# A change to a kernel

A Trainium2 kernel in raw Bass. Each change is traced through the code before it is run; then its result is given, and at the end why.

## The inputs

From the reference program:

~~~python
D_MODEL = 2048
BATCH = 1
SEQ = 512
DEPTH = 1
PLE_DIM = 256
ATT_HEADS = 16
ATT_HD = 64
ATT_W = ATT_HEADS * ATT_HD
ROT_DIM = ATT_HD // 4
ROPE_THETA = 500000.0
DILATION_CFG = ((128, 1), (512, 4), (2048, 16))
HG_HEADS = 8
HG_DK = 128
HG_DV = 128
HG_W = HG_HEADS * HG_DV
HG_F = HG_HEADS * HG_DK
HG_CHUNK = 64
MIX_W = ATT_W + HG_W
SPLITS = (ATT_W, ATT_W, ATT_W, ATT_W,
          HG_F, HG_F, HG_F, HG_W, HG_W)
IN_W = sum(SPLITS)
SPLIT_IDX = [int(i) for i in np.cumsum(SPLITS)[:-1]]
EPS = 1e-6
NEG = -1e30
DEPTH_2 = 2
HEAD_DIM = 128
RET_HEADS = 6
RET_W = RET_HEADS * HEAD_DIM
RET_CHUNK = 128
DIFF_HEADS = 4
DIFF_QK = HEAD_DIM // 2
DIFF_W = DIFF_HEADS * HEAD_DIM
Q_BLOCK = 128
LRU_W = 768
LRU_BLOCKS = 8
LRU_BW = LRU_W // LRU_BLOCKS
CONV_W = 4
LRU_C = 8.0
D_MIX = RET_W + DIFF_W + LRU_W
SPLIT_SIZES = (RET_W, RET_W, RET_W, RET_W,
               DIFF_W, DIFF_W, DIFF_W, DIFF_W,
               LRU_W, LRU_W)
D_IN = sum(SPLIT_SIZES)
def setup_inputs(seed=0):
    out = dict(first_inputs(seed))
    for name, value in second_inputs(seed + 1).items():
        if name != "x":
            out[name + "_2"] = value
    return out
def setup_inputs(seed=0):
    import zlib
    import numpy as np
    out = dict(_drawn_inputs(seed))
    spreads = {}
    factors = {'lb_fwd': 8.0,
     'lb_bwd': 8.0,
     'diff_lambda_k1_2': 2.853,
     'diff_subln_g_2': 3.597,
     'lru_ba_2': 64.0,
     'lru_bx_2': 63.673,
     'lru_conv_b_2': 3.939}
    for name, (base, spread) in spreads.items():
        noise = np.random.default_rng([zlib.crc32(name.encode()), seed]).standard_normal(out[name].shape)
        drawn = base * np.exp(spread * noise) if base else spread * noise
        out[name] = __import__('jax').numpy.asarray(drawn.astype(out[name].dtype))
    for name, factor in factors.items():
        out[name] = (out[name] * factor).astype(out[name].dtype)
    return out
~~~

## The kernel

This version passes the check below. Parts that the changes do not touch are left out, as marked.

~~~python
from contextlib import ExitStack
import numpy as np
import concourse.bass as bass
from concourse import mybir
F32 = mybir.dt.float32
F32R = mybir.dt.float32r
U8 = mybir.dt.uint8
I32 = mybir.dt.int32
ACT = mybir.ActivationFunctionType
ALU = mybir.AluOpType
AX = mybir.AxisListType
P = 128
S = 512
D = 2048
KT = D // P
EPS = 1e-6
NEG = -1e30
ROWS = 36
E_ROW = 16
X_ROW = 14
PRIMED = 1
POOL_LAST = 10
GATE_MIN = -42.0
# ... lines 24 to 29 left out
LAYERS = 2
RET_HEADS, DIF_HEADS, LRU_TILES = 6, 4, 6
LRU_BW = 96
T_PP, T_HGG, T_HG, T_ATT, T_OUT, T_PG, T_L2 = 0, 2, 10, 42, 74, 90, 106
R_LX, R_RET, R_DIF, R_LG, R_OUT, PER_LAYER = 0, 6, 30, 46, 52, 68
NT = T_L2 + LAYERS * PER_LAYER
G_PRE, G_POST, G_PLE, G_HG, LBF, LBB = 0, 16, 32, 48, 49, 65
PAR1 = 81
G2_PRE, G2_POST, G2_SUB, CONV_W, CONV_B, BA, BX, LAM = 0, 16, 32, 33, 57, 63, 69, 75
PAR2 = 81
C_INV, C_EPS, C_LAM = 0, 3, 4
CST = 8
# ... lines 42 to 50 left out
class Tile:
    def __init__(self, c, *terms):
        self.c, self.terms = c, terms
    def plus(self, n):
        return Tile(self.c + n, *self.terms)
    def times(self, k, add=0):
        v = self.c * k + add
        for m, i in self.terms:
            v = i * (m * k) + v
        return v
    def pair(self):
        v = self.c // 2
        for m, i in self.terms:
            v = i * (m // 2) + v
        return v
    @property
    def odd(self):
        return self.c % 2
def build(nc, wt, xT, pT, pos1, pos2, par1, par2, dlam, gw, cst, idn, masks, bias, dec, cmask, out):
    ctx = ExitStack()
    with ctx:
        sems = {}
        def sb(name, shape, dt=F32):
            return ctx.enter_context(nc.sbuf_tensor(name, shape, dt))
        def sem(name):
            if name not in sems:
                sems[name] = ctx.enter_context(nc.semaphore(name))
            return sems[name]
# ... lines 79 to 83 left out
        UH = sb("u_high", [P, KT, S], F32R)
        UL = sb("u_low", [P, KT, S], F32R)
        MIX = sb("mixed", [P, KT, S])
        W = sb("work", [P, ROWS, S])
# ... lines 88 to 91 left out
        ONES = sb("ones", [P, P])
        IDN = sb("identity", [P, P])
        PR1 = sb("params_1", [P, PAR1])
        PR2 = sb("params_2", [P, LAYERS, PAR2])
        LB = sb("lower_bounds", [P, 4, 8])
        DL = sb("lambda_vectors", [P, LAYERS * 4, 64])
        CS = sb("constants", [P, CST])
        SM = sb("small", [P, 64])
        PRIME = sb("prime", [1, len(REUSE_SIGNALS) + 1])
        Z = [ctx.enter_context(nc.psum_tensor(f"z{i}", [P, S], F32)) for i in range(2)]
        SC = [ctx.enter_context(nc.psum_tensor(f"scores{i}", [P, S], F32)) for i in range(2)]
        TP = [ctx.enter_context(nc.psum_tensor(f"turned{i}", [P, S], F32)) for i in range(2)]
        OB = ctx.enter_context(nc.psum_tensor("o_bank", [P, S], F32))
        VB = ctx.enter_context(nc.psum_tensor("v_bank", [P, S], F32))
        def row(r, n=1):
            return W[:, r, :] if n == 1 else W[:, r:r + n, :]
# ... lines 108 to 110 left out
        H = 0
        E = E_ROW
        SQ0, SQ1, ACC, RSTD = 32, 33, 34, 35
        ANG, COS, SIN = {1: 8, 2: 29, 3: 29}, {1: 12, 2: 33, 3: 33}, {1: 13, 2: 34, 3: 34}
        FB, FF, Q, VT, QB, KF, QF, KB, TT, HVN, AT = 0, 1, 2, 3, 4, 5, 6, 7, 8, 10, 11
# ... lines 116 to 134 left out
        ROOT = TP[1]
# ... lines 136 to 140 left out
        def _(sp):
# ... lines 142 to 158 left out
            for count, a, b in ((2, 10, 12), (4, 12, 14), (5, 14, 15), (6, 15, 16)):
                sp.wait_ge(sem("h_last"), count)
                sp.dma_start(out[a:b].rearrange("m p t -> p m t"), W[:, H + a:H + b, :]).then_inc(sem("last_stored"), 16)
        @block.gpsimd
        def _(pool):
# ... lines 164 to 178 left out
            def add_residual(tiles):
                pool.wait_ge(sem("x0_loaded"), 16)
                pool.wait_ge(sem("h_loaded"), LAYERS * 64 + 64)
                with pool.Fori(0, tiles // 2) as i:
                    for s in range(2):
                        pool.wait_ge(sem("tile_scaled"), i * 2 + s + 1)
                        m = i * 2 + s
                        pool.tensor_tensor(W[:, m, :], W[:, m, :], MIX[:, m, :], ALU.add).then_inc(sem("h_new"), 1)
# ... lines 187 to 209 left out
        def _(pe):
            def quarter(t, q, gen=None, spare=None, behind=2):
                bank = Z[t.odd] if spare is None else spare
                if q == 0 and spare is None:
                    if t.c in (T_HGG, T_HGG + 1) and not t.terms:
                        pe.wait_ge(sem("e_out"), 16)
                    else:
                        pe.wait_ge(sem("z_free"), t.times(1, 1 - T_HGG - behind))
# ... lines 218 to 224 left out
                mm.then_inc(sem("w_free"), 1)
            def three_tiles(t, gen):
                pe.wait_ge(sem("z_free"), t.times(1, -T_HGG))
                for q in range(4):
# ... lines 229 to 238 left out
                    mm.then_inc(sem("w_free"), 3)
            def pair_step(t, k, gen, block=1):
                q = k // 4
                if k == 0:
                    pe.wait_ge(sem("z_free"), t.times(1, -T_HGG if block == 1 else -T_HGG - 1))
# ... lines 244 to 246 left out
                c = slice((k - 4 * q) * P, (k - 4 * q + 1) * P)
                hi = [XV[:, XHI[0] + q, c], WH[:, k, :]]
                lo = [XV[:, XLO[0] + q, c], WL[:, k, :]]
                for x in range(2):
                    for n, (w, u) in enumerate(((hi, UH), (hi, UL), (lo, UH))):
                        mm = pe.matmul(FIRST[block][x][:], w[x], u[:, k, :], start=(k == 0 and n == 0),
                                       stop=(k == KT - 1 and n == 2))
                if k % 4 == 3:
                    mm.then_inc(sem("w_free"), 2)
            def two_tiles(t, gen):
                for k in range(KT):
                    pair_step(t, k, gen, 2)
            def third_tiles(t):
                for s in range(2):
                    for q in range(4):
                        quarter(t.plus(2 + s), q, spare=None if s else OUT_BANK)
# ... lines 263 to 273 stand in the diff
                    mm = pe.transpose(bank[:, c * P:(c + 1) * P], src[:, c * P:(c + 1) * P], IDN[:])
                mm.then_inc(sem(done), 1)
            def small_level(j, n, bank, slot):
                if n == 0:
                    pe.wait_ge(sem("qk_ready"), j * 5 + 1)
                else:
                    pe.wait_ge(sem("cf_ready"), j * ROUNDS + n)
                    pe.wait_ge(sem("cb_ready"), j * ROUNDS + n)
                for x in range(0, S, 32):
# ... lines 283 to 285 left out
                    mm = pe.matmul(bank[o:o + 32, at:at + 32], kk, qq, start=True, stop=True)
                return mm
            def half_level(j, n):
                pe.wait_ge(sem("qk_ready"), j * 5 + n - 4)
                h = 1 << (n - 1)
                for x in range(0, S, 2 * h):
                    o = x % P
                    pe.matmul(VB[o:o + h, x + h:x + 2 * h], row(KF)[:, x:x + h], row(QF)[:, x + h:x + 2 * h],
# ... lines 294 to 297 left out
            def hg_work(j, p):
                if p == 1:
                    turn_v(row(VT), (sem("z_free"), j * 4 + (T_HG + 4 - T_HGG)), "hv_turned")
# ... lines 301 to 321 left out
                if p == 11:
# ... lines 323 to 325 left out
                    for c in range(4):
                        bank = TP[c // 2]
# ... lines 328 to 367 left out
            def att_work(j, p, late=None, at=GROUPED):
                if p == 0:
                    turn_v(row(VTA), (sem("qt_ready"), j + 1), "v_turned", VB)
# ... lines 371 to 443 left out
            def dif_work(j, p, late=None):
                at = GROUPED
                if p == 0:
                    turn_v(row(VTA), (sem("dqt_ready"), j + 1), "dv_turned", VB)
# ... lines 448 to 470 left out
            for m in range(KT):
# ... lines 472 to 476 left out
                for k in range(2):
                    for i, (w, u) in enumerate(((WH, PH), (WH, PL), (WL, PH))):
                        mm = pe.matmul(Z[m % 2][:], w[:, 2 * n + k, :], u[:, k, :], start=(k == 0 and i == 0),
                                       stop=(k == 1 and i == 2))
                mm.then_inc(sem("w_free") if n % 2 else sem("e_even"), 1)
            for m in range(8):
                for q in range(4):
                    quarter(Tile(T_HGG + m), q, 0 if m == 0 else None, SPARE.get(m), 4 if m in (4, 5) else 2)
                if m == 2:
                    pe.wait_ge(sem("consts"), 16)
                    pe.wait_ge(sem("ones_set"), 1)
                    sum_rows(row(ACC), OB, (sem("sq_used"), PRIMED + 16), "ss_done")
# ... lines 489 to 492 left out
            step(Tile(T_ATT + 4), work="att", j=0, between={7: lambda: pe.wait_ge(sem("hg_done"), PRIMED + HG_HEADS)})
            with pe.Fori(2, PAIRS) as i:
                step(Tile(T_ATT, (4, i)), work="att", j=i - 1, late=i - 2)
            step(None, work="att", j=PAIRS - 1, late=PAIRS - 2, at=LAST_PAIR, between={p: lambda p=p: pair_step(Tile(T_OUT), p - 1, 1) for p in range(1, 16)})
            pair_step(Tile(T_OUT), 15, 1)
            third_tiles(Tile(T_OUT))
            with pe.Fori(2, KT // 2) as i:
# ... lines 500 to 506 stand in the diff
                    quarter(Tile(T_PG + m), q, None, PG_BANK.get(m), 4)
            with pe.Fori(3, KT // 2) as i:
# ... lines 509 to 515 stand in the diff
                    for q in range(4):
                        quarter(Tile(T_L2 + R_LX + m, (PER_LAYER, l)), q, None, LX_BANK[m])
                        if m == 4 and q == 1:
                            sum_rows(row(ACC), OB, (sem("sq_used"), PRIMED + l * 32 + 64), "ss_done")
                step(Tile(T_L2 + R_RET, (PER_LAYER, l)), behind=(6, 6, 2, 2))
                for h in range(1, RET_HEADS + 1):
                    if h == 1:
                        pe.wait_ge(sem("gw_loaded"), l * 16 + 16)
                        pe.wait_ge(sem("xc_ready"), l * 6 + 6)
                    step(Tile(T_L2 + R_RET + 4 * h, (PER_LAYER, l)), work="ret",
# ... lines 526 to 528 left out
                step(Tile(T_L2 + R_DIF + 4, (PER_LAYER, l)), work="dif", j=l * DIF_HEADS)
                with pe.Fori(2, DIF_HEADS) as i:
                    step(Tile(T_L2 + R_DIF, (PER_LAYER, l), (4, i)),
                         work="dif", j=l * DIF_HEADS + i - 1, late=l * DIF_HEADS + i - 2)
                step(Tile(T_L2 + R_LG, (PER_LAYER, l)), work="dif", j=l * DIF_HEADS + DIF_HEADS - 1,
                     late=l * DIF_HEADS + DIF_HEADS - 2)
                last = l * DIF_HEADS + DIF_HEADS - 1
                for m in range(4, LRU_TILES):
                    for q in range(4):
                        quarter(Tile(T_L2 + R_LG + m, (PER_LAYER, l)), q)
                        if (m, q) == (4, 0):
                            dif_values(last, 2)
                            dif_turn(last, 3)
                        if (m, q) == (5, 0):
                            dif_values(last, 3)
                        if (m, q) == (5, 2):
                            dif_sums(last)
                two_tiles(Tile(T_L2 + R_OUT + l * PER_LAYER), l * 2 + 4)
                third_tiles(Tile(T_L2 + R_OUT + l * PER_LAYER))
                with pe.Fori(2, KT // 2) as i:
# ... lines 549 to 555 stand in the diff
                n = t.plus(1)
                act.wait_ge(sem("w_raw1" if n.odd else "w_raw0"), n.pair() * 16 + 16)
                act.wait_ge(sem("w_free"), t.times(4, q + 1) if taken is None else taken)
                act.activation(WH[:, 4 * q:4 * q + 4, :],
                               RAW[:, n.odd, 512 * q:512 * q + 512].rearrange("p (k c) -> p k c", k=4),
                               ACT.Copy).then_inc(sem("h_ready"), 1)
            def high_apart(t, q, x, buf=None):
                act.wait_ge(sem("w_raw1" if t.odd else "w_raw0"), t.pair() * 16 + 16)
                act.activation(four(XHI[x] + q, buf),
                               RAW[:, t.odd, 512 * q:512 * q + 512].rearrange("p (k c) -> p k c", k=4),
                               ACT.Copy).then_inc(sem("h_ready"), 1)
            def copy(dst, src, done=None, **kw):
                i = act.activation(dst, src, ACT.Copy, **kw)
                if done:
                    i.then_inc(sem(done), 1)
            def inv_root(bank, dst, width, wait, done, out=None):
                act.wait_ge(*wait)
# ... lines 573 to 578 stand in the diff
                act.activation(row(r), row(r), ACT.Ln, bias=ONES[:, 0:1])
                act.drain()
                act.activation(row(r), row(r), ACT.Exp, scale=-1.0).then_inc(sem(done), 1)
            def gate_sigmoid(n):
                act.wait_ge(sem("g_bounded"), n + 1)
                sigmoid(TM, "gexp")
            def hg_copies(j, n):
                h = 1 << (n - 1)
# ... lines 587 to 591 left out
                copy(view(QM[n], h, [[over - h, 2], [2 * h, nb], [1, h]]),
                     view(QF, h, [[-(S + h), 2], [2 * h, nb], [1, h]]), "cf_ready")
                act.wait_ge(sem("hb_ready"), j * ROUNDS + n)
                copy(view(QM[n], 0, [[over + h, 2], [2 * h, nb], [1, h]]),
                     view(QB, 0, [[3 * S + h, 2], [2 * h, nb], [1, h]]), "cb_ready")
            def hg_work(j, p):
# ... lines 598 to 616 left out
                if p == 13:
                    act.wait_ge(sem("hav_done"), PRIMED + j + 1)
                    act.activation(row(HSQ), OB[:], ACT.Square).then_inc(sem("hsq_ready"), 1)
                if p == 14:
                    act.wait_ge(sem("hg_done"), PRIMED + j)
                    inv_root(TP[1], row(HRO), P, (sem("hss_done"), j + 1), "hro_ready")
# ... lines 623 to 643 left out
            def ret_work(j, p, load=None, b=None, cl=None):
                if p == 9:
                    if cl is not None:
                        act.wait_ge(sem("cl_ready"), cl)
                    for g in range(2):
                        act.wait_ge(sem("gate_done"), j * 2 + g + 1)
                        act.wait_ge(sem("scan_done"), PRIMED + j)
                        act.activation(row(LR + g), SC[g][:], ACT.Exp, bias=SM[:, 32 + 6 * g + b:33 + 6 * g + b],
                                       scale=-1.0).then_inc(sem("gate_read"), 1)
                if p == 10:
                    act.wait_ge(sem("r_ready"), j + 1)
                    act.activation(row(LA), row(LR), ACT.Exp, scale=SM[:, 44 + b:45 + b]).then_inc(sem("a_ready"), 1)
                    act.activation(MIX[:, 10 + b, :], row(LR), ACT.Exp, scale=SM[:, 50 + b:51 + b]).then_inc(sem("a_ready"), 1)
                if p == 13:
# ... lines 658 to 660 left out
                    act.activation(MIX[:, 10 + b, :], MIX[:, 10 + b, :], ACT.Exp, scale=0.5).then_inc(sem("mult_ready"), 1)
# ... lines 662 to 668 left out
                if p == 6:
                    act.wait_ge(sem("ret_done"), PRIMED + j)
                    act.wait_ge(sem("rav_done"), PRIMED + j + 1)
                    act.activation(row(NRO), OB[:], ACT.Square).then_inc(sem("rsq_ready"), 1)
                if p == 8:
                    inv_root(TP[1], row(NRO), P, (sem("rss_done"), j + 1), "rro_ready")
# ... lines 675 to 679 left out
            def dif_squares(j):
                act.wait_ge(sem("dif_done"), PRIMED + j)
                act.wait_ge(sem("dav_done"), PRIMED + j * 4 + 4)
                act.activation(row(NRO), OB[:], ACT.Square).then_inc(sem("dsq_ready"), 1)
            def dif_root(j):
                inv_root(TP[1], row(NRO), P, (sem("dss_done"), j + 1), "dro_ready")
            def dif_work(j, p, late=None):
                at = GROUPED
                if p in at["softmax"]:
                    a = at["softmax"][p]
                    w = (a + 1) * P
                    for hd in range(2):
# ... lines 692 to 694 left out
                        act.activation(row(PRB + hd)[:, 0:w], row(SMR + hd)[:, 0:w], ACT.Exp, bias=SM[:, hd:hd + 1],
                                       scale=-1.0, accum_out=SM[:, 2 + hd:3 + hd]).then_inc(sem("dexp_done"), 1)
# ... lines 697 to 709 left out
            def step(t, gate=None, gates=None, hg=None, work=None, j=None, apart=False, between={}, **kw):
                for p in range(16):
                    s, q = divmod(p, 4)
                    if t is not None and apart and s == 3:
                        for n in range(4 if q == 0 else 0):
                            high_apart(t.plus(4), n, 0, XV)
                    elif t is not None:
                        high(t.plus(s), q)
# ... lines 718 to 721 left out
                    if hg is not None and p in (3, 7, 11):
                        act.wait_ge(sem("sg_bounded"), hg * 3 + p // 4 + 1)
                        sigmoid(SE, "sg_exp")
# ... lines 725 to 727 left out
                        gate_sigmoid(gate)
                    if gates is not None and q == 3:
                        gate_sigmoid(gates + s)
            def operand(t, src, scale=None, new=None, late=None, weights=True, done=None, taken=None, third=None):
                act.wait_ge(sem("w_free"), t.times(4))
                for q, (a, b) in enumerate(((0, 8), (8, 12), (12, 14), (14, 16))):
                    if late is not None and a == 14:
# ... lines 735 to 740 stand in the diff
                            if scale is None:
                                act.activation(UH[:, m, :], src[:, m, :], ACT.Copy).then_inc(sem("uh_ready"), 1)
                            else:
                                act.activation(UH[:, m, :], src[:, m, :], ACT.Copy,
                                               scale=scale[:, bass.ds(m, 1)]).then_inc(sem("uh_ready"), 1)
                        if third is not None and q == 0:
                            high(t.plus(1), n + 1, third - 2 + n)
                    if weights:
                        high(t, q)
                    if done is not None:
                        done(q, a, b)
                    if taken is not None and q < 3:
                        high(t.plus(2), q, taken + 3 * q)
            def squares(t, n):
                for m in range(KT):
                    act.wait_ge(sem("sq_used"), PRIMED + n + max(m - 1, 0))
                    act.activation(row(SQ0 + m % 2), row(H + m), ACT.Square).then_inc(sem("sq_ready"), 1)
# ... lines 758 to 771 stand in the diff
                    if loads:
                        loads[s]()
                for s in range(2):
                    one(t.plus(2 + s), 2 + s, s, n + s + 1, bank=None if s else OUT_BANK)
                with act.Fori(2, KT // 2 - 1) as i:
                    for s in range(2):
                        one(Tile(t.c + s, *t.terms, (2, i)), i * 2 + s, s, i * 2 + n + s - 1)
                one(t.plus(14), 14, 0, n + 13)
                if last == "three":
# ... lines 781 to 790 stand in the diff
                                  ).then_inc(sem(done), 16)
            act.dma_start(MIX[:, 14:16, :], pT.rearrange("k p t -> p k t")).then_inc(sem("p_loaded"), 16)
            act.dma_start(PR1[:], par1).then_inc(sem("cs_loaded"), 16)
            act.dma_start(CS[:], cst).then_inc(sem("cs_loaded"), 16)
            act.preload_act_table_set("natural_log_exp_and_others")
            act.wait_ge(sem("p_loaded"), 16)
            for k in range(2):
                copy(PH[:, k, :], MIX[:, 14 + k, :], "ph_ready")
            for q in range(4):
                act.wait_ge(sem(f"w_first{q}" if q < 3 else "w_raw0"), 16)
                act.activation(WH[:, 4 * q:4 * q + 4, :], RAW[:, 0, 512 * q:512 * q + 512].rearrange("p (k c) -> p k c", k=4),
                               ACT.Copy).then_inc(sem("h_ready"), 1)
# ... lines 803 to 808 left out
            for m in range(KT):
                if m % 2 == 0:
                    act.wait_ge(sem("e_even"), m // 2 + 1)
                else:
                    act.wait_ge(sem("w_free"), m // 2 + 1)
# ... lines 814 to 818 left out
            for l in range(LAYERS):
                act.dma_start(PR2[:, l, :], par2[l]).then_inc(sem("par_loaded"), 16)
# ... lines 821 to 823 left out
            act.dma_start(e_dram.rearrange("m p t -> p m t"), W[:, E:E + 16, :]).then_inc(sem("e_stored"), 16)
            act.wait_ge(sem("lb_diff"), 1)
            act.activation(SM[:, 16:32], SM[:, 0:16], ACT.Exp).then_inc(sem("lb_exp"), 1)
# ... lines 827 to 831 left out
            inv_root(OB, row(RSTD), D, (sem("ss_done"), 1), "rstd_ready")
# ... lines 833 to 864 left out
            act.dma_start(W[:, BIAS:BIAS + 4, :], bias).then_inc(sem("tab1_loaded"), 16)
# ... lines 866 to 871 left out
            def operand_quarter(q):
# ... lines 873 to 877 left out
                for m in range(4 * q, min(4 * q + 4, 14)):
                    copy(UH[:, m, :], MIX[:, m, :], "uh_ready")
            def late_tile():
                act.wait_ge(sem("att_done"), PRIMED + PAIRS - 1)
                copy(UH[:, 14, :], MIX[:, 14, :], "uh_ready")
            def next_output(q):
                high(Tile(T_OUT + 1), q, 4 * T_OUT + 2 * q + 2)
            step(Tile(T_OUT - 4), gate=PAIRS + 7, work="att", j=PAIRS - 2, late=PAIRS - 3, apart=True,
                 between={p: lambda q=q: operand_quarter(q) for p, q in ((13, 0), (14, 1), (15, 2))})
            step(None, work="att", j=PAIRS - 1, late=PAIRS - 2, at=LAST_PAIR, between={0: lambda: operand_quarter(3), 6: late_tile,
                 **{p: lambda q=q: next_output(q) for p, q in ((5, 0), (9, 1), (13, 2))}})
            act.wait_ge(sem("att_done"), PRIMED + PAIRS)
            copy(UH[:, 15, :], MIX[:, 15, :], "uh_ready")
            def layer_params(l):
                for n in range(2):
                    act.wait_ge(sem("lam_dot"), l + 1)
# ... lines 894 to 900 stand in the diff
            operand(Tile(T_PG), W[:, H:H + 16, :], new=0, weights=False, done=load_e, taken=4 * T_PG + 3,
                    third=4 * T_PG)
            high(Tile(T_PG + 2), 3, 4 * T_PG + 12)
            def pg_evict(t, s, cnt, bank=None):
                act.wait_ge(sem("sq_used"), PRIMED + cnt)
                act.wait_ge(sem("w_free"), t.times(4, 4))
                act.activation(row(SQ0 + s), (Z[s] if bank is None else bank)[:], ACT.Exp, scale=-1.0).then_inc(sem("z_free"), 1)
            def pg_square(m, s, cnt):
                act.wait_ge(sem("pg_prod"), cnt)
                act.activation(row(SQ0 + s), MIX[:, m, :], ACT.Square).then_inc(sem("sq_ready"), 1)
                act.drain()
                copy(MIX[:, m, :], MIX[:, m, :], scale=PR1[:, G_PLE:G_PLE + 16][:, bass.ds(m, 1)])
            def pg_slot(t, m, s, squares, bank=None):
                for q in range(4):
                    high(t, q)
                    if q % 2 and q // 2 < len(squares):
                        pg_square(*squares[q // 2])
                pg_evict(t, s, m + 31, bank)
            pg_evict(Tile(T_PG), 0, 32)
            pg_evict(Tile(T_PG + 1), 1, 32)
            pg_square(0, 0, 1)
            pg_evict(Tile(T_PG + 2), 0, 33, PG_BANK[2])
            pg_slot(Tile(T_PG + 3), 3, 1, ((1, 1, 2), (2, 0, 3)), PG_BANK[3])
            with act.Fori(2, KT // 2 - 1) as i:
                for s in range(2):
                    m = i * 2 + s
                    pg_slot(Tile(T_PG + s, (2, i)), m, s, ((i * 2 + (s - 1), 1 - s, i * 2 + s),))
            pg_slot(Tile(T_PG + 14), 14, 0, ((13, 1, 14),))
            for q in range(4):
                high_apart(Tile(T_L2), q, 0)
# ... lines 931 to 941 stand in the diff
                        weights=False, taken=three + 3, third=three if l else None)
                act.wait_ge(sem("h_new"), l * 16 + 32)
                for g in range(4):
                    act.dma_start(out[4 * g:4 * g + 4].rearrange("m p t -> p m t"), W[:, H + 4 * g:H + 4 * g + 4, :]
                                  ).then_inc(sem("h_stored"), 16)
                for m in range(KT):
                    act.wait_ge(sem("sq_used"), PRIMED + l * 32 + 48 + max(m - 1, 0))
                    act.activation(row(SQ0 + m % 2), row(H + m), ACT.Square).then_inc(sem("sq_ready"), 1)
                    if m == 3:
                        high(Tile(T_L2 + 2, (PER_LAYER, l)), 3, three + 12)
                    if m in (5, 8, 11, 14):
                        high(Tile(T_L2 + R_LX + 3, (PER_LAYER, l)), m // 3 - 1)
                act.wait_ge(sem("w_free"), three + 12)
# ... lines 955 to 957 left out
                for m in range(4, LRU_TILES):
                    for q in range(4):
                        high(Tile(T_L2 + R_LX + m, (PER_LAYER, l)), q)
                        if m == 4 and q == 2:
                            inv_root(OB, row(RSTD), D, (sem("ss_done"), l + 2), "rstd_ready")
# ... lines 963 to 966 left out
                act.dma_start(W[:, GW:GW + 7, :], gw[l].rearrange("p (r t) -> p r t", r=7)).then_inc(sem("gw_loaded"), 16)
# ... lines 968 to 988 left out
                for q in range(4):
# ... lines 990 to 999 left out
                    for m in range(4 * q, min(4 * q + 4, 15)):
                        copy(UH[:, m, :], MIX[:, m, :], "uh_ready")
                act.wait_ge(sem("lru_done"), l * 6 + 6)
                copy(UH[:, 15, :], MIX[:, 15, :], "uh_ready")
                def next_output(q):
                    high(t.plus(1), q, t.times(4, 2 * q + 2))
                for q in range(3):
                    next_output(q)
                def behind_second():
                    next_output(3)
# ... lines 1010 to 1016 stand in the diff
            for a, b in ((0, 2), (2, 4), (4, 6), (6, 8), (8, 9), (9, 10)):
                act.wait_ge(sem("h_new"), n + b)
                act.dma_start(out[a:b].rearrange("m p t -> p m t"), W[:, H + a:H + b, :]).then_inc(sem("h_stored"), 16)
            act.wait_ge(sem("h_stored"), LAYERS * 64 + 96)
            act.wait_ge(sem("last_stored"), 64)
        @block.vector
        def _(v):
            def wait_apart(name, value):
                value = value if isinstance(value, int) else v.to_reg(value)
                v.wait_ge(sem("ones_set"), 1)
                v.wait_ge(sem(name), value)
            def rstd_mul(t, dst, bank=None, taken=None):
                v.drain()
                v.wait_ge(sem("w_free"), t.times(4, 4) if taken is None else taken)
                v.tensor_tensor(dst, (Z[t.odd] if bank is None else bank)[:], row(RSTD), ALU.mult).then_inc(sem("z_free"), 1)
            def sigmoid_of(r):
                v.tensor_scalar(row(r), row(r), 1.0, None, ALU.add)
# ... lines 1034 to 1036 left out
            def bounded():
                v.drain()
                v.tensor_scalar(row(TM), row(RW), GATE_MIN, None, ALU.max).then_inc(sem("g_bounded"), 1)
# ... lines 1040 to 1045 left out
            def rotated(t, dst, cos, sin, half, scale):
                z = Z[t.odd]
                v.drain()
                v.wait_ge(sem("w_free"), t.times(4, 4))
                v.scalar_tensor_tensor(out=row(dst), in0=z[:], scalar=scale, in1=row(cos), op0=ALU.mult, op1=ALU.mult)
                for o in range(0, P, half):
                    first = (o // half) % 2 == 0
# ... lines 1053 to 1055 left out
                i.then_inc(sem("z_free"), 1)
                v.drain()
                v.tensor_tensor(row(dst), row(dst), row(TM), ALU.add)
            def take_heads(done):
                v.drain()
                v.tensor_copy(row(QT), row(QN))
                v.tensor_copy(row(KTR), row(KN)).then_inc(sem(done), 1)
            def hg_prepare(j):
# ... lines 1064 to 1071 left out
                v.tensor_tensor(row(KS), row(KF), row(KB), ALU.add).then_inc(sem("hb_ready"), 1)
# ... lines 1073 to 1098 left out
            def merge(bank, levels):
                for slot, n in enumerate(levels):
                    src = bank[:, slot * P:(slot + 1) * P]
# ... lines 1102 to 1108 left out
            def hg_work(j, p):
# ... lines 1110 to 1122 left out
                if p == 9:
                    products(j, 8)
                    v.wait_ge(sem("dia_free"), PRIMED + j + 1)
                    for g in range(4):
                        a = W[32 * g:32 * g + 32]
                        dst = bass.AP(a.tensor, a.offset + AT * S + 32 * g, [a.ap[0], [S + P, 4], [1, 32]])
                        i = v.tensor_copy(dst, row(AC)[32 * g:32 * g + 32, 0:P].rearrange("p (c t) -> p c t", c=4))
                    i.then_inc(sem("at_ready"), 1)
                if p == 15:
# ... lines 1132 to 1134 left out
                    dst = MIX[:, j, :]
# ... lines 1136 to 1141 left out
            def att_out(j, bank=OB):
                v.wait_ge(sem("av_done"), PRIMED + j * 4 + 4)
                v.tensor_tensor(MIX[:, j + 8, :], bank[:], MIX[:, j + 8, :], ALU.mult).then_inc(sem("att_done"), 1)
# ... lines 1145 to 1168 left out
            def lru_work(j, p, b):
# ... lines 1170 to 1192 left out
                if p == 14:
# ... lines 1194 to 1196 left out
                    v.tensor_tensor_scan(M2, row(LA), I_, 0.0, ALU.mult, ALU.add).then_inc(sem("scan_done"), 1)
# ... lines 1198 to 1217 left out
            def dif_work(j, p, m=None, late=None):
                at = GROUPED
                if p in at["scores"]:
                    a = at["scores"][p]
                    w = (a + 1) * P
                    for hd in range(2):
                        wait_apart("ds_done", j * 8 + 2 * a + hd + 1)
                        v.tensor_tensor_reduce(row(SMR + hd)[:, 0:w], SC[hd][:, 0:w], row(CM)[:, S - w:S], -1.0, 3.0e38,
                                               ALU.add, ALU.min, SM[:, hd:hd + 1]).then_inc(sem("dsm_done"), 1)
                if p in at["softmax"]:
# ... lines 1228 to 1235 left out
                    v.scalar_tensor_tensor(out=row(PRB)[:, 0:w], in0=row(PRB + 1)[:, 0:w], scalar=SM[:, 6:7],
                                           in1=row(PRB)[:, 0:w], op0=ALU.mult, op1=ALU.add).then_inc(sem("dp_ready"), 1)
# ... lines 1238 to 1240 left out
            def step(t, rot=None, scales=None, gate=None, hg=None, work=None, j=None, lru=None, take=None, fin=None, open_gate=False, between={}, **kw):
                for p in range(16):
# ... lines 1243 to 1248 left out
                    if hg is not None:
                        if p in (3, 7, 11):
                            rstd_mul(t.plus(s), row(SG))
                            v.drain()
                            v.tensor_scalar(row(SE), row(SG), GATE_MIN, None, ALU.max).then_inc(sem("sg_bounded"), 1)
# ... lines 1254 to 1299 left out
            def low_tile(m, n, src, scale):
                v.wait_ge(sem("uh_ready"), m + 1 + n)
                hi = UH[:, m, :].bitcast(F32)
                if scale is None:
                    v.tensor_tensor(UL[:, m, :], src[:, m, :], hi, ALU.subtract).then_inc(sem("u_ready"), 1)
                else:
                    v.scalar_tensor_tensor(out=UL[:, m, :], in0=src[:, m, :], scalar=scale[:, bass.ds(m, 1)], in1=hi,
                                           op0=ALU.mult, op1=ALU.subtract).then_inc(sem("u_ready"), 1)
# ... lines 1308 to 1310 left out
            def sum_squares(n, last=True):
                def one(s, cnt, first=False):
                    v.wait_ge(sem("sq_ready"), cnt)
                    if first:
                        i = v.tensor_copy(row(ACC), row(SQ0))
                    else:
                        i = v.tensor_tensor(row(ACC), row(ACC), row(SQ0 + s), ALU.add)
                    i.then_inc(sem("sq_used"), 1)
                    v.drain()
                one(0, n + 1, True)
                one(1, n + 2)
                with v.Fori(1, KT // 2 - 1) as i:
                    for s in range(2):
                        one(s, i * 2 + n + s + 1)
                one(0, n + 15)
                if last:
                    one(1, n + 16)
            def scale_tile(m):
                v.tensor_tensor(MIX[:, m, :], MIX[:, m, :], ROOT[:], ALU.mult).then_inc(sem("tile_scaled"), 1)
            def scale_tiles(m, k):
                r = ROOT[:]
                r = bass.AP(r.tensor, r.offset, [r.ap[0], [0, k], [1, S]])
                v.tensor_tensor(MIX[:, m:m + k, :], MIX[:, m:m + k, :], r, ALU.mult)
            def add_tiles(m, k):
                v.drain()
# ... lines 1336 to 1346 stand in the diff
                        low_tile(lows, n, W[:, H:H + 16, :], scale)
                        lows += 1
                for m in range(lows, 16):
                    low_tile(m, n, W[:, H:H + 16, :], scale)
            def layer_params(l):
                v.wait_ge(sem("par_loaded"), 32 * LAYERS)
                for n in range(2):
                    v.tensor_tensor(DL[:, 4 * l + 2 * n, :], DL[:, 4 * l + 2 * n, :], DL[:, 4 * l + 2 * n + 1, :], ALU.mult)
                v.drain()
                for n in range(2):
                    i = v.tensor_reduce(SM[:, 8 + n:9 + n], DL[:, 4 * l + 2 * n, :], AX.X, ALU.add)
                i.then_inc(sem("lam_dot"), 1)
                lam = PR2[:, l, LAM:LAM + 6]
                v.tensor_scalar(SM[:, 12:18], lam, -1.0, None, ALU.mult)
                v.tensor_scalar(SM[:, 24:30], lam, 0.0, None, ALU.min)
                v.tensor_scalar(SM[:, 32:44], PR2[:, l, BA:BA + 12], -1.0, None, ALU.mult)
# ... lines 1363 to 1422 left out
            v.memset(ONES[:], 1.0).then_inc(sem("ones_set"), 1)
# ... lines 1424 to 1430 left out
            v.tensor_tensor(SM[:, 8:16], PR1[:, LBB + 8:LBB + 16], PR1[:, LBB:LBB + 8], ALU.subtract).then_inc(sem("lb_diff"), 1)
# ... lines 1432 to 1487 left out
            def pg_tile(m, s, cnt):
                v.wait_ge(sem("z_free"), cnt)
                sigmoid_of(SQ0 + s)
                v.drain()
                v.tensor_tensor(MIX[:, m, :], row(SQ0 + s), MIX[:, m, :], ALU.mult).then_inc(sem("pg_prod"), 1)
            def pg_sum(s, cnt, first=False):
                v.wait_ge(sem("sq_ready"), cnt)
                if first:
                    i = v.tensor_copy(row(ACC), row(SQ0))
                else:
                    i = v.tensor_tensor(row(ACC), row(ACC), row(SQ0 + s), ALU.add)
                i.then_inc(sem("sq_used"), 1)
                v.drain()
            v.wait_ge(sem("e0_loaded"), 16)
            for s in range(2):
                pg_tile(s, s, T_PG + s - 1)
                pg_sum(s, 32 + s + 1, s == 0)
            for a, b, loads in ((1, 4, ()), (4, 6, (1,)), (6, 7, (2, 3))):
                for q in loads:
                    v.wait_ge(sem(f"e{q}_loaded"), 16)
                with v.Fori(a, b) as i:
                    for s in range(2):
                        pg_tile(i * 2 + s, s, i * 2 + (T_PG + s - 1))
# ... lines 1511 to 1517 stand in the diff
                wait_apart("rstd_ready", l + 2)
                for m in range(LRU_TILES):
                    if m == LRU_TILES - 1:
                        for n in range(2):
                            lru_conv(n, l)
                    rstd_mul(Tile(T_L2 + R_LX + m, (PER_LAYER, l)), row(XC + m + 1), LX_BANK.get(m),
                             4 * (T_L2 + l * PER_LAYER) + 12 if m < 3 else None)
# ... lines 1525 to 1533 left out
                step(Tile(T_L2 + R_RET, (PER_LAYER, l)), rot=(CTR, STR, 64), scales=scr, take="rqt_ready", gate=(gl, 0),
                     between={p: lambda m=m: lru_conv(m, l) for p, m in ((0, 2), (4, 3), (7, 4), (9, 5))})
                for h in range(1, RET_HEADS):
                    step(Tile(T_L2 + R_RET + 4 * h, (PER_LAYER, l)), rot=(CTR, STR, 64), scales=scr,
# ... lines 1538 to 1564 left out
            wait_apart("root_ready", LAYERS + 2)
# ... lines 1566 to 1568 left out
            for m, upto in ((10, 7), (12, 10), (14, 10)):
# ... lines 1570 to 1572 left out
                for o in range(2):
                    v.tensor_tensor(W[:, m + o, :], W[:, m + o, :], LAST[m + o - POOL_LAST][:],
                                    ALU.add).then_inc(sem("h_last"), 1)
# ... lines 1576 to 1583 left out
def constants():
# ... lines 1585 to 1608 left out
    bias = np.where(count > 0, np.log(np.maximum(count, 1)), NEG).astype(np.float32)
    bias = np.ascontiguousarray(bias.reshape(4, P, S).transpose(1, 0, 2))
# ... lines 1611 to 1639 left out
        both = []
# ... lines 1641 to 1666 left out
~~~

## The check

Each version is built for the chip and then run in the instruction-level simulator with its race detector on. The run must end, and the outputs must be finite and agree with the reference within bounds. A version can fail by a data race, a semaphore race, a deadlock, NaN or inf, wrong values, a read of memory that it has not written, or a refusal by the build. The simulator fills memory that was never written with NaN and refuses most reads of bytes that still belong to an earlier tile.

## Change 1, to the kernel above

~~~diff
--- before.py
+++ after.py
@@ -263,11 +263,14 @@
             def sum_rows(src, bank, wait, done):
                 pe.wait_ge(*wait)
                 pe.matmul(bank[:], ONES[:], src, start=True, stop=True).then_inc(sem(done), 1)
-            def sum_rows_last(n):
+            def sum_rows_last(n, r):
                 pe.wait_ge(sem("sq_used"), PRIMED + n + 15)
-                pe.matmul(OB[:], ONES[:], row(ACC), start=True, stop=False)
+                for bank, t in ((OB, slice(0, S // 2)), (VB, slice(S // 2, S))):
+                    pe.matmul(bank[:, 0:S // 2], ONES[:], row(ACC)[:, t], start=True, stop=False)
+                pe.wait_ge(sem("sq_half"), r)
+                pe.matmul(OB[:, 0:S // 2], ONES[:], row(SQ1)[:, 0:S // 2], start=False, stop=True).then_inc(sem("sum_half"), 1)
                 pe.wait_ge(sem("sq_ready"), n + 16)
-                pe.matmul(OB[:], ONES[:], row(SQ1), start=False, stop=True).then_inc(sem("sq_used"), 1)
+                pe.matmul(VB[:, 0:S // 2], ONES[:], row(SQ1)[:, S // 2:S], start=False, stop=True).then_inc(sem("sq_used"), 1)
             def turn_v(src, wait, done, bank=TP[0]):
                 pe.wait_ge(*wait)
                 for c in range(4):
@@ -500,7 +503,7 @@
                 for s in range(2):
                     for q in range(4):
                         quarter(Tile(T_OUT + s, (2, i)), q)
-            sum_rows_last(16)
+            sum_rows_last(16, 1)
             three_tiles(Tile(T_PG), 2)
             for m in range(3, 6):
                 for q in range(4):
@@ -509,7 +512,7 @@
                 for s in range(2):
                     for q in range(4):
                         quarter(Tile(T_PG + s, (2, i)), q)
-            sum_rows_last(32)
+            sum_rows_last(32, 2)
             for l in range(LAYERS):
                 three_tiles(Tile(T_L2 + l * PER_LAYER), l * 2 + 3)
                 for m in range(3, LRU_TILES):
@@ -549,7 +552,7 @@
                     for s in range(2):
                         for q in range(4):
                             quarter(Tile(T_L2 + R_OUT + l * PER_LAYER + s, (2, i)), q)
-                sum_rows_last(l * 32 + 64)
+                sum_rows_last(l * 32 + 64, l + 3)
         @block.scalar
         def _(act):
             def high(t, q, taken=None):
@@ -573,6 +576,17 @@
                 act.activation(dst, bank[:], ACT.Ln, bias=CS[:, C_EPS:C_EPS + 1], scale=1.0 / width)
                 act.drain()
                 act.activation(dst if out is None else out, dst, ACT.Exp, scale=-0.5).then_inc(sem(done), 1)
+            def square_halves(dst, src):
+                for t, done in ((slice(0, S // 2), "sq_half"), (slice(S // 2, S), "sq_ready")):
+                    act.activation(dst[:, t], src[:, t], ACT.Square).then_inc(sem(done), 1)
+            def root_halves(n, r):
+                for bank, t, wait, done in ((OB, slice(0, S // 2), (sem("sum_half"), r), "root_half"),
+                                            (VB, slice(S // 2, S), (sem("sq_used"), PRIMED + n + 16), "root_ready")):
+                    act.wait_ge(*wait)
+                    act.activation(row(ACC)[:, t], bank[:, 0:S // 2], ACT.Ln, bias=CS[:, C_EPS:C_EPS + 1], scale=1.0 / D)
+                    act.drain()
+                    dst, src = (row(SQ0)[:, t], row(ACC)[:, t]) if bank is OB else (ROOT[:], row(ACC))
+                    act.activation(dst, src, ACT.Exp, scale=-0.5).then_inc(sem(done), 1)
             def sigmoid(r, done):
                 act.activation(row(r), row(r), ACT.Exp, scale=-1.0)
                 act.drain()
@@ -735,6 +749,14 @@
                         act.wait_ge(*late)
                     parts = ((0, 2), (2, 5), (5, 8)) if third is not None and q == 0 else ((a, b),)
                     for n, (x, y) in enumerate(parts):
+                        if new is not None and x == 0:
+                            for c, ready, value in ((slice(0, S // 2), "h_half", new // 16 + 1),
+                                                    (slice(S // 2, S), "h_new", new + 1)):
+                                act.wait_ge(sem(ready), value)
+                                i = act.activation(UH[:, 0, c], src[:, 0, c], ACT.Copy,
+                                                   **({} if scale is None else {"scale": scale[:, 0:1]}))
+                            i.then_inc(sem("uh_ready"), 1)
+                            x = 1
                         with act.Fori(x, y) as m:
                             if new is not None:
                                 act.wait_ge(sem("h_new"), m + 1 + new)
@@ -758,14 +780,17 @@
                     if m % 4 == 3:
                         high(t, m // 4)
             def out_slots(t, n, gain, root, loads=(), last="next", pair=False):
-                def one(tt, m, s, used, first=False, quarters=4, taken=None, bank=None):
+                def one(tt, m, s, used, first=False, quarters=4, taken=None, bank=None, halves=False):
                     for q in range(quarters):
                         if not first:
                             high(tt, q)
                     act.wait_ge(sem("w_free"), tt.times(4, 4) if taken is None else taken)
                     act.wait_ge(sem("sq_used"), PRIMED + used)
                     bank = Z[s] if bank is None else bank
-                    act.activation(row(SQ0 + s), bank[:], ACT.Square).then_inc(sem("sq_ready"), 1)
+                    if halves:
+                        square_halves(row(SQ0 + s), bank)
+                    else:
+                        act.activation(row(SQ0 + s), bank[:], ACT.Square).then_inc(sem("sq_ready"), 1)
                     copy(MIX[:, m, :], bank[:], "z_free", scale=gain[:, bass.ds(m, 1)])
                 for s in range(2):
                     one(t.plus(s), s, s, n, s == 0 or pair, taken=t.times(4, 8) if pair else None, bank=FIRST[1 if n == 16 else 2][s])
@@ -781,10 +806,10 @@
                     for x in range(2):
                         for q in range(4):
                             high_apart(t.plus(16 + x), q, x)
-                one(t.plus(15), 15, 1, n + 14, quarters=0)
+                one(t.plus(15), 15, 1, n + 14, quarters=0, halves=True)
                 if last == "three":
                     high(t.plus(17), 0, t.times(4, 61))
-                inv_root(OB, row(ACC), D, (sem("sq_used"), PRIMED + n + 16), root, ROOT[:])
+                root_halves(n, root)
             def load_h(src, done):
                 for g in range(4):
                     act.dma_start(W[:, H + 4 * g:H + 4 * g + 4, :], src[4 * g:4 * g + 4].rearrange("m p t -> p m t")
@@ -894,7 +919,7 @@
                     act.activation(SM[:, 10 + n:11 + n], SM[:, 8 + n:9 + n], ACT.Exp).then_inc(sem("lam_exp"), 1)
                 act.wait_ge(sem("lam_abs"), l + 1)
                 act.activation(SM[:, 18:24], SM[:, 12:18], ACT.Exp, scale=-1.0).then_inc(sem("lam_e"), 1)
-            out_slots(Tile(T_OUT), 16, PR1[:, G_POST:G_POST + 16], "root_ready",
+            out_slots(Tile(T_OUT), 16, PR1[:, G_POST:G_POST + 16], 1,
                       (lambda: None, lambda: (next_output(3), load_h(xT, "h_loaded"), layer_params(0))), last="three", pair=True)
             def load_e(q, a, b):
                 act.dma_start(MIX[:, a:b, :], e_dram[a:b].rearrange("m p t -> p m t")).then_inc(sem(f"e{q}_loaded"), 16)
@@ -931,11 +956,15 @@
             pg_square(14, 0, 15)
             for q in range(4):
                 high_apart(Tile(T_L2 + 1), q, 1)
-            pg_evict(Tile(T_PG + 15), 1, 32 + 14)
+            act.wait_ge(sem("z_free"), T_PG + 16 - T_HGG)
+            sigmoid(SQ1, "pg_last")
             for q in range(4):
                 high(Tile(T_L2 + 1), q, 4 * T_L2 - 3 + q)
-            pg_square(15, 1, 16)
-            inv_root(OB, row(ACC), D, (sem("sq_used"), PRIMED + 48), "root_ready", ROOT[:])
+            act.wait_ge(sem("pg_prod"), 16)
+            square_halves(row(SQ1), MIX[:, 15, :])
+            act.drain()
+            copy(MIX[:, 15, :], MIX[:, 15, :], scale=PR1[:, G_PLE + 15:G_PLE + 16])
+            root_halves(32, 2)
             for l in range(LAYERS):
                 three = 4 * (T_L2 + l * PER_LAYER)
                 operand(Tile(T_L2, (PER_LAYER, l)), W[:, H:H + 16, :], PR2[:, l, G2_PRE:G2_PRE + 16], l * 16 + 16,
@@ -1010,7 +1039,7 @@
                     load_h(out, "h_loaded")
                     if l + 1 < LAYERS:
                         layer_params(l + 1)
-                out_slots(Tile(T_L2 + R_OUT, (PER_LAYER, l)), l * 32 + 64, PR2[:, l, G2_POST:G2_POST + 16], "root_ready",
+                out_slots(Tile(T_L2 + R_OUT, (PER_LAYER, l)), l * 32 + 64, PR2[:, l, G2_POST:G2_POST + 16], l + 3,
                           loads=(lambda: act.wait_ge(sem("h_stored"), l * 64 + 64), behind_second),
                           last="three" if l + 1 < LAYERS else "none", pair=True)
             n = LAYERS * 16 + 16
@@ -1336,11 +1365,18 @@
                 v.tensor_tensor(W[:, H + m:H + m + k, :], W[:, H + m:H + m + k, :], MIX[:, m:m + k, :],
                                 ALU.add).then_inc(sem("h_new"), k)
             def new_operand(root, n, loaded, scale=None):
-                wait_apart("root_ready", root)
                 v.wait_ge(sem("x0_loaded"), 16)
                 v.wait_ge(sem("h_loaded"), loaded)
-                lows = 0
-                for m, k in ((0, 1), (1, 1), (2, 1), (3, 1), (4, 2), (6, 2), (8, 2), (10, 2), (12, 2), (14, 2)):
+                for t, ready, done in ((slice(0, S // 2), "root_half", "h_half"), (slice(S // 2, S), "root_ready", "h_new")):
+                    wait_apart(ready, root)
+                    v.tensor_tensor(MIX[:, 0, t], MIX[:, 0, t], (row(SQ0) if ready == "root_half" else ROOT)[:, t], ALU.mult)
+                    v.drain()
+                    v.tensor_tensor(W[:, H, t], W[:, H, t], MIX[:, 0, t], ALU.add).then_inc(sem(done), 1)
+                scale_tiles(1, 1)
+                low_tile(0, n, W[:, H:H + 16, :], scale)
+                add_tiles(1, 1)
+                lows = 1
+                for m, k in ( (2, 1), (3, 1), (4, 2), (6, 2), (8, 2), (10, 2), (12, 2), (14, 2)):
                     scale_tiles(m, k)
                     add_tiles(m, k)
                     while lows < m:
@@ -1511,7 +1547,10 @@
                         pg_sum(s, i * 2 + 32 + s + 1)
             pg_tile(14, 0, T_PG + 13)
             pg_sum(0, 47)
-            pg_tile(15, 1, T_PG + 14)
+            v.wait_ge(sem("w_free"), 4 * (T_PG + 16))
+            v.tensor_scalar(row(SQ1), Z[1][:], GATE_MIN, None, ALU.max).then_inc(sem("z_free"), 1)
+            v.wait_ge(sem("pg_last"), 1)
+            v.tensor_tensor(MIX[:, 15, :], row(SQ1), MIX[:, 15, :], ALU.mult).then_inc(sem("pg_prod"), 1)
             for l in range(LAYERS):
                 new_operand(l + 2, l * 32 + 48, l * 64 + 64, PR2[:, l, G2_PRE:G2_PRE + 16])
                 sum_squares(l * 32 + 48)
~~~

### Trace

1. The hunks, in order:
- `sum_rows_last(n, r)`: ACC is summed in halves into `OB[:, 0:256]` and `VB[:, 0:256]`. SQ1 is added in halves, with new waits on `sq_half`, a new increment `sum_half`, and `sq_used` last.
- Three calls pass r = 1, 2, l + 3.
- `square_halves` and `root_halves`: Square into a row by halves. Ln reads OB then VB into ACC; Exp goes to `SQ0[:, 0:256]` (`root_half`), then to all of ROOT (`root_ready`).
- `operand`: tile 0 goes into `UH[:, 0]` by halves, gated by `h_half` and `h_new`.
- `out_slots`: tile 15 uses halves, and `root` becomes a number.
- Last PLE gate tile: clamp on Vector, `sigmoid(SQ1, "pg_last")` on Scalar, product on Vector.
- `new_operand`: tile 0 by halves, then `low_tile(0)` ahead of `add_tiles(1, 1)`.

2. Counts of the new semaphores. `sq_half` rises once in each `out_slots` and once in the PLE block: 1 (T_OUT), 2 (PLE), 3 and 4 (layers). The PE waits are 1, 2, l + 3 = 3, 4. `sum_half` rises by one per `sum_rows_last`, and `root_halves` waits 1, 2, 3, 4. `root_half` and `root_ready` follow with the same numbers; `new_operand(l + 2)` waits 2 and 3, and the final Vector wait is LAYERS + 2 = 4. `h_half` becomes 1, 2, 3; `new // 16 + 1` with new = 0, 16, 32 gives 1, 2, 3. Each has one incrementing engine. The calls all agree.

3. `sq_ready` and `sq_used`. Only the second half of a split square bumps `sq_ready`, so tile 15 still yields n + 16. The last PE matmul still gives `sq_used` n + 16. For n = 32, `pg_sum(0, 47)` gives PRIMED + 47, which PE awaits, and PE then makes 48, which `root_halves(32, 2)` awaits.

4. Is the accumulation sound? OB and VB are separate banks, each opened by one start=True and closed by one start=False over the same columns 0:256. The Trainium skill's PSUM page says a first matmul clears bits only in its own bank, so neither group clears the other. Scalar reads OB after `sum_half`, which sits on OB's closing matmul, while PE may write VB: different banks, no collision.

5. Is VB free when PE opens it? PE has waited for `sq_used` n + 15, made by Vector after tile 14's square on Scalar. Scalar evictions of earlier tiles, in whatever spare bank, stand before that square in its FIFO. Vector reads of VB from attention stand before that add. Closed for all three calls.

6. Can the following `three_tiles` write VB before Scalar's second Ln? Its bank list is among lines left out. Suppose VB is there: its matmuls read UH tile 0. `uh_ready` for tile 0 comes only after `h_new` ≥ new + 1, which Vector raises after `root_ready`, which follows Ln on VB. The operand's data dependency orders the write even in that case. The final LAST banks are touched only behind `root_ready` 4.

7. ACC: Scalar overwrites `ACC[:, 0:256]` after `sum_half`. Both ACC-reading matmuls were issued before that increment; the Trainium skill's TensorE page says matmuls complete in program order, so both reads are over. The second half of ACC follows `sq_used`. The second Exp reads all of ACC, both halves holding Ln values, after `act.drain()`. ROOT therefore has all 512 columns.

8. SQ0 holds the first half root. Its last reader was Vector's `one(0, n + 15)` or `pg_sum(0, 47)`; that add gives `sq_used`, then PE gives `sum_half`, then Scalar writes. Next writer: `squares`/`pg_evict` on Scalar after `operand`, which waited `h_half`, raised after Vector's read. In the last round nobody reads it. No stale or early overwrite remains.

9. SQ1 in halves: PE reads columns 0:256 after `sq_half` while Scalar writes 256:512, which are disjoint bytes. The T_OUT and layer calls wait on `sq_used` n + 14, after tile 13's use of SQ1.

10. `operand`. With `third` given, parts are (0,2), (2,5), (5,8); the first becomes tile 0 by hand plus Fori(1, 2). Without it, Fori(1, 8). Later q have x = 8, 12, 14, untouched. `uh_ready` rises once for tile 0, on the second of two activations in a strict FIFO. Total is still 16. Operands keep their dtypes; the scale column 0 is right.

11. `new_operand`, first trip. x0 and h loads are awaited first. MIX tile 0 columns 0:256 use SQ0, drain, add to W, `h_half`. The second half uses ROOT after `root_ready`, drain, add, `h_new` + 1. `scale_tiles(1, 1)`, then `low_tile(0)` waits `uh_ready` n + 1. Could that block? Scalar needs only `h_half` and `h_new` + 1 for tile 0, plus the old `w_free` wait, so it proceeds. Its `uh_ready` also proves W tile 0 complete before Vector reads it. `add_tiles(1, 1)` drains and gives +1; at m = 2, `low_tile(1)` follows. Middle m = 8 with k = 2 does lows 6 and 7; the end does 14 and 15. `h_new` totals 1 + 1 + 2 + 12 = 16.

12. Moving the h-load waits ahead of the root wait: `load_h` is issued in `loads[1]`, at tile 1 of `out_slots`, before Scalar needs anything from this Vector block. No cycle.

13. The last PLE tile. Vector waits `w_free` ≥ 4·(90 + 16) = 424; the old `t.times(4, 4)` at tile 105 is 424. It reads Z[1] and bumps `z_free`. Scalar waits 90 + 16 − 2 = 104, the old `T_PG + 14` = 104. Is Vector's increment ordered against Scalar's for tile 14? `pg_sum(0, 47)` waited for tile 14's square, which Scalar issued after that eviction. PE's `three_tiles` waits 106 − 2 = 104, so it cannot enter Z[1] early.

14. SQ1 there: Vector's read by tile 13's sum precedes its clamp write. The three Scalar passes compute exp(−x), ln(1 + e), exp(−ln); the clamp at −42 gives e^42 ≈ 1.7e18, finite. `pg_last` = 1 gates the product, `pg_prod` = 16 gates the new squares over SQ1. MIX tile 15's e values were awaited through the loads (2, 3). A drain stands between square and in-place scaling.

15. Scalar's `high(Tile(T_L2 + 1), q, 4 * T_L2 - 3 + q)` waits 421 to 424, reached with tile 105; Vector needs only 424. Five semaphore names are added; the existing total is not printed.

16. The riskiest new access is the VB sum beside following matmuls in banks not printed. The chain VB Ln, `root_ready`, `h_new`, `uh_ready`, PE closes it. No count or ordering fault emerged, so a pass is forecast.

Verdict before the run: it passes the check (chance of passing: 88 in 100).

### Result

The version passed the check.

## Why change 1 passed

A near version failed with a data race:

~~~text
PsumBankConflict: PSUM bank conflict (core 0): Activation WRITE(turned1) and the earlier DVE READ(turned1) both use PSUM bank 5, partitions 0-31, and nothing orders them: the earlier instruction is DVE instruction #961 and engine Activation is only synchronized with DVE instructions through #960.
Prior Instruction I-16658 : DVE TensorTensor wait:S[root_half]>=1 out=[dt.float32@mixed_set:[[8192, 128], [1, 256]]] in=[dt.float32@mixed_set:[[8192, 128], [1, 256]], dt.float32@turned1_set:[[512, 128], [1, 256]]] op=AluOpType.mult 
[cut]
~~~

From that version to this one:

~~~diff
--- before.py
+++ after.py
@@ -586,5 +586,6 @@
                     act.activation(row(ACC)[:, t], bank[:, 0:S // 2], ACT.Ln, bias=CS[:, C_EPS:C_EPS + 1], scale=1.0 / D)
                     act.drain()
-                    act.activation(ROOT[:, t], row(ACC)[:, t], ACT.Exp, scale=-0.5).then_inc(sem(done), 1)
+                    dst, src = (row(SQ0)[:, t], row(ACC)[:, t]) if bank is OB else (ROOT[:], row(ACC))
+                    act.activation(dst, src, ACT.Exp, scale=-0.5).then_inc(sem(done), 1)
             def sigmoid(r, done):
                 act.activation(row(r), row(r), ACT.Exp, scale=-1.0)
@@ -1369,5 +1370,5 @@
                 for t, ready, done in ((slice(0, S // 2), "root_half", "h_half"), (slice(S // 2, S), "root_ready", "h_new")):
                     wait_apart(ready, root)
-                    v.tensor_tensor(MIX[:, 0, t], MIX[:, 0, t], ROOT[:, t], ALU.mult)
+                    v.tensor_tensor(MIX[:, 0, t], MIX[:, 0, t], (row(SQ0) if ready == "root_half" else ROOT)[:, t], ALU.mult)
                     v.drain()
                     v.tensor_tensor(W[:, H, t], W[:, H, t], MIX[:, 0, t], ALU.add).then_inc(sem(done), 1)
~~~

The place most likely to break was the root bank. `ROOT = TP[1]` is the PSUM tensor `turned1`, bank 5 in the message. In the near version Scalar wrote `ROOT[:, t]` twice, one half at a time, while Vector multiplied tile 0 by `ROOT[:, 0:256]` after `root_half`. Scalar's second Exp had no wait on that Vector read. The halves are disjoint columns, but they share one bank and the same partitions. The message names exactly this pair: the Activation write of `turned1` and the DVE TensorTensor waiting `S[root_half]>=1`.

The rule is in the message and in the Trainium skill's PSUM page: two engines on one bank and quadrant must be ordered, whatever the columns.

In this version `dst, src = (row(SQ0)[:, t], row(ACC)[:, t]) if bank is OB else (ROOT[:], row(ACC))` puts the first root half in SBUF. Vector reads `row(SQ0)` after `root_half` and touches ROOT only after `root_ready`, which Scalar's single full write raises. That write also fills columns 0:256 for the later tiles. The sums are kept apart likewise: OB and VB are different banks, so Scalar can read one while PE writes the other.

On a chip. No chip run of this version is shown, and a pass in the simulator leaves that open.

The trace in hindsight. The forecast was right. Steps 7 and 8 hold the deciding facts: ROOT is written once, in full, and the first half root lives in SQ0. But the trace never asked whether Scalar's ROOT write could meet Vector's half-0 work, and step 16 called the VB sum riskiest; the near run points to ROOT.

Step 8 is loose only in naming its next writer: "`squares`/`pg_evict` on Scalar after `operand`". After the layer `operand`, the printed writer is the inline loop `for m in range(KT)`, also on Scalar behind `h_half`, so the closure stands.

Step 6 rested on left-out bank lists and supposed VB; step 5 likewise leaned on unprinted attention reads. The pass settles both for the simulator.

To carry over. When a PSUM result is split so that another engine can start on the first half, check the bank and quadrant rather than the columns: the first half's reader and the second half's writer need a wait between them or separate memories.
